# Two-layer trunk of attention, retention and gated feed-forward blocks

A Trainium2 kernel in Tile, and a series of changes to it. Each change is traced through the code, then its result is given.

The first layer mixes by attention over eight units of eight query blocks: four units with the difference of two softmaxes and four with two local heads each. The second layer mixes by retention and a gated spatial product, and each layer ends in a feed-forward network of seven block products. In the attention mixer a generator `fill` yields projection matmuls piece by piece, and `emit` draws them between the blocks' scores and weighted sums at a pace computed from `due` and `done`. Large products run as three matmuls over the high and low parts made by `split`, with sums in PSUM banks, copies on the scalar and vector engines and loads on the sync queue. Semaphores follow the order in which the code writes and reads each tile, and every SBUF or PSUM pool tag bounds how many tiles are live.

## The inputs

The reference program's inputs, by name, type and shape:

~~~text
x: float32 [1, 1024, 1024]
w_in_even: float32 [1, 1024, 3072]
lam_q1: float32 [1, 64]
lam_k1: float32 [1, 64]
lam_q2: float32 [1, 64]
lam_k2: float32 [1, 64]
diff_subln_g: float32 [1, 128]
rel_bias: float32 [1, 8, 257]
w_out_even: float32 [1, 1024, 1024]
w_in_odd: float32 [1, 1024, 2560]
ret_gn_g: float32 [1, 512]
ret_gn_b: float32 [1, 512]
sgu_ln_g: float32 [1, 512]
sgu_ln_b: float32 [1, 512]
sgu_w: float32 [1, 4, 128, 128]
sgu_b: float32 [1, 4, 128]
w_out_odd: float32 [1, 1024, 1024]
ln_mix_g: float32 [2, 1024]
ln_mix_b: float32 [2, 1024]
ffn_w_gate: float32 [2, 1024, 2816]
ffn_w_up: float32 [2, 1024, 2816]
ffn_w_down: float32 [2, 2816, 1024]
ln_ffn_g: float32 [2, 1024]
ln_ffn_b: float32 [2, 1024]
~~~

## The kernel

This version passes the check below. Parts that the changes do not touch are left out, as marked.

~~~python
import math
from contextlib import ExitStack
import numpy as np
import concourse.bass as bass
import concourse.tile as tile
from concourse import mybir
from concourse.masks import make_identity
from concourse._compat import with_exitstack
F32 = mybir.dt.float32
F32R = mybir.dt.float32r
AF = mybir.ActivationFunctionType
ALU = mybir.AluOpType
PSUM = bass.MemoryType.PSUM
DRAM = bass.MemoryType.DRAM
P = 128
D = 1024
KT = D // P
SEQ = 1024
NB = SEQ // P
DEPTH = 2
D_FF = 2816
ALPHA = (2.0 * DEPTH) ** 0.25
LAM_INIT = 0.8 - 0.6 * math.exp(0.0)
EPS = 1e-5
AHEAD = 2
NEG = -1e30
PASSES = ((0, 0), (0, 1), (1, 0))
@with_exitstack
def tile_trunk(
# ... lines 30 to 32 left out
    ln_mix_g, ln_mix_b, ffn_w_gate, ffn_w_up, ffn_w_down, ln_ffn_g, ln_ffn_b,
    c_alibi, c_decay, c_qdec, c_kdec, out,
):
    nc = tc.nc
    V, A, G, T, S = nc.vector, nc.scalar, nc.gpsimd, nc.tensor, nc.sync
    const = ctx.enter_context(tc.tile_pool(name="const", bufs=1))
    xpool = ctx.enter_context(tc.tile_pool(name="xpool", bufs=4))
    wpool = ctx.enter_context(tc.tile_pool(name="wpool", bufs=8))
    rpool = ctx.enter_context(tc.tile_pool(name="rpool", bufs=3))
    small = ctx.enter_context(tc.tile_pool(name="small", bufs=4))
    dpool = ctx.enter_context(tc.tile_pool(name="dpool", bufs=1, space=DRAM))
    mmp = ctx.enter_context(tc.tile_pool(name="mmp", bufs=2, space=PSUM))
    ident = const.tile([P, P], F32, name="ident")
    make_identity(nc, ident)
    nident = const.tile([P, P], F32R, name="nident")
    V.tensor_scalar_mul(nident, ident, -1.0)
    nhalf = const.tile([P, 4], F32, name="nhalf")
    V.memset(nhalf, -0.5)
    def mm_tile(name):
        return mmp.tile([P, 512], F32, tag="mm", name=name)
    def split(dst, src):
        A.copy(dst[:, 0], src)
        V.tensor_sub(dst[:, 1], src, dst[:, 0].bitcast(F32))
    more_w, more_r = [], []
    turn = [0, 0]
    def w_unit(name, base=False):
        n = 8 + (more_w[-1][1] if more_w else 0)
        i = 0 if base else turn[0] % n
        turn[0] += not base
        return (wpool if i < 8 else more_w[-1][0]).tile([P, 2, 512], F32R, tag="w", name=f"w_{name}")
    def raw_tile(name):
        i = turn[1] % (3 + (more_r[-1][1] if more_r else 0))
        turn[1] += 1
        return (rpool if i < 3 else more_r[-1][0]).tile([P, 1024], F32, tag="raw", name=name)
    def load_raw(view, name):
        raw = raw_tile(f"raw_{name}")
        if len(view.shape) == 3:
            a, b = view.shape[1:]
            S.dma_start(raw[:, :a * b].rearrange("p (a b) -> p a b", a=a), view)
        else:
            S.dma_start(raw[:, :view.shape[1]], view)
        return raw
    def load_w(view, name, pick=None):
        raw = load_raw(view, name)
        r = []
        for i in (0, 1):
            w = (pick or w_unit)(f"{name}_{i}")
            split(w, raw[:, i * 512:(i + 1) * 512])
            r.append(w)
        return r
    def col_w(dram, c0, name):
        return load_w(dram[:, c0:c0 + P].rearrange("(k p) f -> p k f", p=P), name)
    def col2_w(dram, c0, name, pick=None):
        r = []
        for i in (0, 1):
            r += load_w(dram[512 * i:512 * i + 512, c0:c0 + 256].rearrange("(k p) f -> p k f", p=P), f"{name}_{i}", pick)
        return r
    def gemm_T(ps, w, xh):
        n = 0
        for k in range(KT):
            for a, b in PASSES:
                T.matmul(ps, w[k // 4][:, a, (k % 4) * P:(k % 4 + 1) * P], xh[k // 4][:, k % 4, b, :],
                         start=n == 0, stop=n == 3 * KT - 1)
                n += 1
            if k < KT - 1:
                yield 0.65
    def gemm_R(ps, ws, xh, b4):
        n = 0
        for k in range(KT):
            for a, b in PASSES:
                T.matmul(ps, xh[k // 4][:, k % 4, a, b4 * P:(b4 + 1) * P],
                         ws[k // 2][:, b, (k % 2) * 256:(k % 2) * 256 + 256], start=n == 0, stop=n == 3 * KT - 1)
                n += 1
            if k < KT - 1:
                yield 0.33
    def run(gen):
        for _ in gen:
            pass
    def x_tile(name, pool=None, tag="xT"):
        return (pool or xpool).tile([P, 4, 2, 512], F32R, tag=tag, name=name)
    def new_x(name):
        return [[x_tile(f"{name}_{h}{c}") for c in (0, 1)] for h in (0, 1)]
    def row_to_x(row, xt, b4, tpool, name, tag="tr", pe=False):
        ps = tpool.tile([P, 4, P], F32, tag=tag, name=f"xt_{name}")
# ... lines 117 to 126 left out
    def ln_stats(src, n, name, st=None):
        s0, st = st, small.tile([P, n, 6], F32, tag="st", name=f"st_{name}")
# ... lines 129 to 132 left out
        mv = small.tile([P, 2], F32, tag="mv", name=f"mv_{name}")
        V.bn_aggr(mv, st.rearrange("p a b -> p (a b)"))
        rstd = small.tile([P, 1], F32, tag="rstd", name=f"rstd_{name}")
# ... lines 136 to 138 left out
    def layer_norm(row, gb, n, name, act=False, st=None):
        mv, rstd = ln_stats(row, n, name, st)
        if act:
            nm = small.tile([P, 1], F32, tag="c", name=f"nm_{name}")
# ... lines 143 to 149 left out
    def load_gb(pool, g, b, n, name):
        r = []
        for i, a in enumerate((g, b)):
            t = pool.tile([P, n], F32, tag=f"gb{i}_{n}", name=f"gb{i}_{name}")
            S.dma_start(t, a.partition_broadcast(P))
            r.append(t)
        return r
    class OutProj:
        def __init__(self, dram, res, name):
            self.dram, self.res, self.name, self.y = dram, res, name, [None, None]
            self.xo, self.w = [[], []], [[], []]
            self.o_rows = dpool.tile([KT, P, SEQ], F32, name=f"o_rows_{name}")
            self.kept = {}
        def take(self, k, h, o):
            if k < KT - 1:
                S.dma_start(self.o_rows[k, :, h * 512:(h + 1) * 512], o)
            else:
                self.kept[h] = o
# ... lines 168 to 180 left out
        def weights(self, c, nh):
            sl = slice(nh * 512, (nh + 1) * 512)
            for k in (4 * c, 4 * c + 2):
                self.w[c].append(load_w(self.dram[k * P:(k + 2) * P, sl].rearrange("(k p) f -> p k f", p=P),
                                        f"{self.name}{k}{nh}"))
# ... lines 186 to 196 left out
        def first(self):
            for nh in (0, 1):
                self.weights(0, nh)
            for h in (0, 1):
                self.split_o(0, h)
            self.part = [xpool.tile([P, 4, 1024], F32, tag="xT", name=f"part_{self.name}_{h}") for h in (0, 1)]
            for nh in (0, 1):
                sl = slice(nh * 512, (nh + 1) * 512)
                for h in (0, 1):
                    for b4 in range(4):
                        if b4 % 2 == 0:
                            xr = load_raw(self.res(4 * h + b4, sl), f"xr_{self.name}_{h}{b4}{nh}")
                        ps = yield from self.product(0, nh, h, b4)
                        V.scalar_tensor_tensor(self.part[h][:, b4, sl], xr[:, (b4 % 2) * 512:(b4 % 2 + 1) * 512], ALPHA, ps,
                                               op0=ALU.mult, op1=ALU.add)
                        yield 0.65
                    if nh == 1 and h == 0 and 0 in self.kept:
                        self.split_o(1, 0)
                if nh == 0:
                    self.weights(1, 0)
        def middle(self):
            self.weights(1, 1)
            for h in (0, 1)[len(self.xo[0]) - 1:]:
                self.split_o(1, h)
        def second(self, h, b4):
            for nh in (0, 1):
                sl = slice(nh * 512, (nh + 1) * 512)
                ps = yield from self.product(1, nh, h, b4)
                V.tensor_add(self.y[h][:, b4, sl], ps, self.part[h][:, b4, sl])
                yield 0.65
    def even_mixer():
        with ExitStack() as st:
            vp = st.enter_context(tc.tile_pool(name="e_v", bufs=11))
            qp = st.enter_context(tc.tile_pool(name="e_qk", bufs=2))
            op_ = st.enter_context(tc.tile_pool(name="e_o", bufs=2))
            sp = st.enter_context(tc.tile_pool(name="e_s", bufs=2 * AHEAD + 2))
            bp = st.enter_context(tc.tile_pool(name="e_bias", bufs=2))
            tp = st.enter_context(tc.tile_pool(name="e_t", bufs=6))
            cp = st.enter_context(tc.tile_pool(name="e_c", bufs=1))
            scp = st.enter_context(tc.tile_pool(name="e_ps", bufs=3, space=PSUM))
            trp = st.enter_context(tc.tile_pool(name="e_tr", bufs=2, space=PSUM))
            pvp = st.enter_context(tc.tile_pool(name="e_pv", bufs=1, space=PSUM))
            xT = new_x("x0")
            def load_row(t):
                row = sp.tile([P, 1024], F32, tag="s", name=f"x_{t}") if t < 6 else raw_tile(f"x_{t}")
                S.dma_start(row, x[0, t * P:(t + 1) * P, :])
                return row
            def transposed_row(t, row):
                for c in (0, 1):
                    ps = scp.tile([P, 4, P], F32, tag="sc", name=f"xps_{t}_{c}")
                    for k in range(4):
                        T.transpose(ps[:, k], row[:, (4 * c + k) * P:(4 * c + k + 1) * P], ident)
                    sl = slice((t % 4) * P, (t % 4 + 1) * P)
                    xh = xT[t // 4][c]
                    A.copy(xh[:, :, 0, sl], ps)
                    V.tensor_sub(xh[:, :, 1, sl], ps, xh[:, :, 0, sl].bitcast(F32))
# ... lines 253 to 256 left out
            def weights(n, u):
                at = seq.index((n, u))
                for m, z in seq[at:at + 2]:
                    if (m, z) not in loaded:
                        qc = 128 * z if z < 4 else 1536 + 128 * (z - 4)
                        vc = (1024 if z < 4 else 2560) + 256 * ((z % 4) // 2)
                        loaded[m, z] = col2_w(w_in, vc, f"v{z}") if m == "v" else \
                            col_w(w_in, qc + (512 if m == "k" else 0), f"{m}{z}")
                return loaded[n, u]
            def project(u):
                k2 = qp.tile([P, 2, SEQ], F32R, tag="k", name=f"k_{u}")
                q2 = [None, None]
                qks[u] = q2, k2
                def product(nm, h):
# ... lines 271 to 273 left out
                    if nm == "q":
                        q = q2[h] = qp.tile([P, 4, 512], F32R, tag="q", name=f"q_{u}_{h}", bufs=3)
# ... lines 276 to 284 left out
                def values(ts):
                    ws = weights("v", u)
                    vt = vts.setdefault(u // 2, [])
                    for t in ts:
                        ps = mm_tile("vps")
                        yield from gemm_R(ps[:, :256], ws, xT[t // 4], t % 4)
                        if u < 4:
                            if t % 2 == 0:
                                two = vp.tile([P, 2, 256], F32, tag="v", name=f"v_{u}_{t}")
                            vt.append(two[:, t % 2])
                            A.copy(vt[t], ps[:, :256])
                        else:
                            vt.append(vp.tile([P, 2, 256], F32R, tag="v", name=f"v_{u}_{t}"))
                            split(vt[t], ps[:, :256])
                        yield 0.33
                for h in (0, 1):
                    for nm in "qk":
                        yield from product(nm, h)
                    if u % 2 == 0:
                        yield from values(range(4 * h, 4 * h + 4))
            biases, oTu = {}, {}
            def begin(u):
                if u < 4:
                    bias = biases[u] = bp.tile([P, 1024], F32, tag="bias", name=f"ab_{u}")
                    S.dma_start(bias, c_alibi[u])
                    V.memset(bias[0:64, 960:1024], 8 * NEG)
                    return
                bias = biases[u] = bp.tile([P, 2, 512], F32, tag="bias", name=f"bb_{u}")
                for m in (0, 1):
                    hd = 2 * (u - 4) + m
                    rv = tp.tile([P, 256], F32, tag="rv", name=f"rv_{hd}", bufs=1)
                    row = rel_ext[hd]
                    S.dma_start(rv, bass.AP(tensor=row.tensor, offset=row.offset + 1, ap=[[1, P], [1, 256]]))
                    bt = bias[:, m]
                    clip = small.tile([P, 1], F32, tag="clip", name=f"clip_{hd}", bufs=1)
                    S.dma_start(clip, row[256:257].partition_broadcast(P))
                    V.tensor_scalar_mul(bt[:, 256:512], rv[:, ::-1], 8.0)
                    V.tensor_scalar_mul(bt[:, 0:256], clip.broadcast_to([P, 256]), 8.0)
                    V.memset(bt[0:64, 448:512], 8 * NEG)
                    V.memset(bt[64:128, 0:64], 8 * NEG)
            class Block:
                def __init__(self, u, i):
                    self.u, self.i, self.a = u, i, u < 4
                    self.j0 = 0 if self.a else max(0, i - 4)
                    self.nb = i + 1 - self.j0
                    self.L = self.nb * P
                    self.nm = f"{u}_{i}"
                    step = 4 if self.a else 2
                    self.groups = [(g, min(step, self.nb - g)) for g in range(0, self.nb, step)]
                    self.t_p, self.t_v = (0.107, 0.22) if self.a else (0.214, 0.32)
                    self.cuts = [self.L] if self.L <= (512 if self.a else 384) else [512, self.L - 512] if self.a else [self.L - 384, 384]
                    self.cost_s = 4 * sum(max(n / 2400, 0.1) for n in self.cuts)
                    self.cost_p = self.nb * (self.t_p + self.t_v) + 0.11
                def scores(self):
                    u, i, L = self.u, self.i, self.L
                    if i == 0:
                        begin(u)
                    q2, k2 = qks[u]
                    self.mx = small.tile([P, 2], F32, tag="mx", name=f"mx_{self.nm}")
                    self.sm = small.tile([P, 2], F32, tag="sm", name=f"sm_{self.nm}")
                    self.s = [sp.tile([P, 1024], F32, tag="s", name=f"s_{self.nm}_{m}") for m in (0, 1)]
                    m2 = small.tile([P, 2, 2], F32, tag="m2", name=f"m2_{self.nm}")
                    q, qb = q2[i // 4], slice(i % 4 * P, i % 4 * P + P)
                    at = 0
                    for c, n in enumerate(self.cuts):
                        kb = slice(self.j0 * P + at, self.j0 * P + at + n)
                        sc = [scp.tile([P, 512], F32, tag="sc", name=f"sc_{self.nm}_{m}_{c}") for m in (0, 1)]
                        for m in (0, 1):
                            T.matmul(sc[m][:, :n], q[:, m, qb], k2[:, m, kb], start=True, stop=False)
                        yield 2 * n / 2400
                        for m in (0, 1):
                            T.matmul(sc[m][:, :n], q[:, 2 + m, qb], k2[:, m, kb], start=False, stop=True)
                        for m in (0, 1):
                            b0 = 1024 - L + at if self.a else 512 - n if at + n == L else 64 if self.j0 == 0 and self.nb == 4 else 0
                            bias = biases[u][:, b0:b0 + n] if self.a else biases[u][:, m, b0:b0 + n]
                            V.tensor_tensor_reduce(out=self.s[m][:, at:at + n], in0=sc[m][:, :n], in1=bias, scale=1.0,
                                                   scalar=-3.0e38, op0=ALU.add, op1=ALU.max, accum_out=m2[:, m, c:c + 1])
                        at += n
                        if c + 1 < len(self.cuts):
                            yield 2 * n / 2400
                    nc_ = len(self.cuts)
                    for m in (0, 1):
                        s = self.s[m]
                        V.scalar_tensor_tensor(self.mx[:, m:m + 1], m2[:, m, 0:1], m2[:, m, nc_ - 1:nc_], eighth,
                                               op0=ALU.max, op1=ALU.mult)
                        A.activation(s[:, :L], s[:, :L], AF.Exp, bias=self.mx[:, m:m + 1], scale=0.125,
                                     accum_out=self.sm[:, m:m + 1])
                    self.rs = small.tile([P, 2], F32, tag="rs", name=f"rs_{self.nm}")
                    V.reciprocal(self.rs, self.sm)
                    if self.a:
                        c = small.tile([P, 1], F32, tag="c", name=f"c_{self.nm}")
                        V.scalar_tensor_tensor(c, self.sm[:, 0:1], nlam, self.rs[:, 1:2], op0=ALU.mult, op1=ALU.mult)
                        V.scalar_tensor_tensor(self.s[0][:, :L], self.s[1][:, :L], c, self.s[0][:, :L],
                                               op0=ALU.mult, op1=ALU.add)
                    else:
                        A.activation(self.s[0][:, :L], self.s[0][:, :L], AF.Copy, scale=self.rs[:, 0:1])
                        V.tensor_scalar_mul(self.s[1][:, :L], self.s[1][:, :L], self.rs[:, 1:2])
                    yield 2 * n / 2400
                def transposes(self, z):
                    g, n = self.groups[z]
                    ps = trp.tile([P, 4, P], F32, tag="tr", name=f"pt_{self.nm}_{z}")
                    at = 0
                    for j in range(n):
                        for m in (0,) if self.a else (0, 1):
                            T.transpose(ps[:, at], self.s[m][:, (g + j) * P:(g + j + 1) * P], ident)
                            at += 1
                    if not self.a:
                        hi, lo = (tp.tile([P, 4, P], F32R, tag="pt", name=f"pts_{self.nm}_{z}{b}") for b in (0, 1))
                        A.copy(hi[:, :at], ps[:, :at])
                        V.tensor_sub(lo[:, :at], ps[:, :at], hi[:, :at].bitcast(F32))
                        return hi, lo
                    pt = tp.tile([P, 4, P], F32, tag="pt", name=f"pts_{self.nm}_{z}")
                    if z % 2:
                        V.tensor_copy(pt[:, :at], ps[:, :at])
                    else:
                        A.copy(pt[:, :at], ps[:, :at])
                    return pt
                def weighted(self, z, pt):
                    g, n = self.groups[z]
                    if z == 0:
                        self.o = pvp.tile([P, 2, P], F32, tag="pv", name=f"pv_{self.nm}")
                    c0 = (self.u % 2) * P
                    for j in range(n):
                        v = vts[self.u // 2][self.j0 + g + j]
                        first, end = g + j == 0, g + j == self.nb - 1
                        if self.a:
                            T.matmul(self.o[:, 0], pt[:, j], v[:, c0:c0 + P], start=first, stop=end)
                        else:
                            for n, (a, b) in enumerate(PASSES):
                                T.matmul(self.o, v[:, a, c0:c0 + P], pt[b][:, 2 * j:2 * j + 2], start=first and n == 0, stop=end and n == 2)
                def scale(self):
                    osb = self.osb = tp.tile([P, P], F32, tag="osb", name=f"osb_{self.nm}", bufs=2)
                    o, rs = self.o[:, 0], self.rs
                    sq = small.tile([P, 1], F32, tag="sq", name=f"sq_{self.nm}")
                    A.activation(osb, o, AF.Square, scale=rs[:, 0:1], accum_out=sq)
                    V.tensor_scalar(sq, sq, 1.0 / P, EPS, op0=ALU.mult, op1=ALU.add)
                    G.tensor_tensor(sq, sq, nhalf[:, 0:1], op=ALU.pow)
                    V.tensor_scalar(osb, o, rs[:, 0:1], sq, op0=ALU.mult, op1=ALU.mult)
                def dst(self):
                    if self.i % 4 == 0:
                        oTu[self.u, self.i // 4] = op_.tile([P, 512], F32, tag="oT", name=f"oT_{self.nm}")
                    at = self.i % 4 * P
                    return oTu[self.u, self.i // 4][:, at:at + P]
                def taken(self):
                    if self.i % 4 == 3:
                        op.take(self.u, self.i // 4, oTu[self.u, self.i // 4])
                def out(self):
                    ps = trp.tile([P, P], F32, tag="tr", name=f"ot_{self.nm}")
                    T.transpose(ps, self.osb, ident)
                    V.tensor_scalar_mul(self.dst(), ps, g8)
                    self.taken()
                def evacuate(self):
                    dst = self.dst()
                    for m in (0, 1):
                        r = slice(m * 64, (m + 1) * 64)
                        V.tensor_copy(dst[r], self.o[r, m])
                    self.taken()
                def values(self, last):
                    G_ = len(self.groups)
                    pts = []
                    lag = 1 if self.a else 2
                    for z in range(G_ + lag):
                        if z < G_:
                            pts.append(self.transposes(z))
                            yield self.t_p * self.groups[z][1]
                        if z == G_ // 2 and last is not None and last.a:
                            last.out()
                            yield 0.107
# ... lines 453 to 464 left out
            def projections():
                for u in range(8):
                    yield from project(u)
                yield from op.first()
            fill = projections()
            due = {5: 4, 8: 5, 11: 6, 13: 7}
            for n in range(16):
# ... lines 472 to 474 left out
            lv = tp.tile([P, 4, 64], F32, tag="rv", name="lv", bufs=1)
            for j, a in enumerate((lam_q1, lam_k1, lam_q2, lam_k2)):
                S.dma_start(lv[:, j], a[0].partition_broadcast(P))
            ld = cp.tile([P, 2], F32, name="ld")
            for j in (0, 1):
                V.tensor_tensor_reduce(out=lv[:, 2 * j], in0=lv[:, 2 * j], in1=lv[:, 2 * j + 1], scale=1.0, scalar=0.0,
                                       op0=ALU.mult, op1=ALU.add, accum_out=ld[:, j:j + 1])
            A.activation(ld, ld, AF.Exp)
            nlam = cp.tile([P, 1], F32, name="nlam")
            V.tensor_sub(nlam, ld[:, 1:2], ld[:, 0:1])
            V.tensor_scalar_add(nlam, nlam, -LAM_INIT)
            g8 = cp.tile([P, 1], F32, name="g8")
            S.dma_start(g8, diff_subln_g.rearrange("a p -> p a"))
            V.tensor_scalar_mul(g8, g8, 1.0 - LAM_INIT)
            eighth = cp.tile([P, 1], F32, name="eighth")
            V.memset(eighth, -0.125)
            blocks = [Block(u, i) for u in range(8) for i in range(NB)]
            N = len(blocks)
            S_ = N + AHEAD
# ... lines 494 to 504 left out
            done, owed = 10.4, 0.0
            def emit(gens, rate):
                nonlocal owed, done
                while gens:
                    for g in list(gens):
                        cost = next(g, None)
                        if cost is None:
                            while g in gens:
                                gens.remove(g)
                            continue
                        owed += cost * rate
                        while owed > 0:
                            c = next(fill, 1e9)
                            owed -= c
                            done += c
            for t in range(S_):
                s = blocks[t] if t < N else None
                p = blocks[t - AHEAD] if 0 <= t - AHEAD < N else None
                q = blocks[t - AHEAD - 1] if 0 <= t - AHEAD - 1 < N else None
                level = max((w - done + sum(main[t:d + 1])) / (d + 1 - t) for w, d in due if d >= t)
                rate = max(level - main[t], 0) / main[t]
                v, s = [p.values(q)] if p else [], [s.scores()] * (1 if s.a else 2) if s else []
# ... lines 527 to 530 left out
    def odd_mixer(xT, zw0, res):
        with ExitStack() as st:
            p2 = st.enter_context(tc.tile_pool(name="o_2", bufs=2))
            cp = st.enter_context(tc.tile_pool(name="o_c", bufs=1))
            p1 = st.enter_context(tc.tile_pool(name="o_1", bufs=1))
            smp = st.enter_context(tc.tile_pool(name="o_ps", bufs=4, space=PSUM))
            trp = st.enter_context(tc.tile_pool(name="o_tr", bufs=2, space=PSUM))
            w_in = w_in_odd[0]
            op = OutProj(w_out_odd[0], res, "o")
            op_ = st.enter_context(tc.tile_pool(name="o_o", bufs=2))
            decay = cp.tile([P, 4, P], F32, name="decay")
            S.dma_start(decay, c_decay)
            qdec = cp.tile([P, 2, P], F32, name="qdec")
            S.dma_start(qdec, c_qdec)
            kdec = cp.tile([P, 4], F32, name="kdec")
            S.dma_start(kdec, c_kdec)
            gng = cp.tile([P, 4], F32, name="gng")
            S.dma_start(gng, ret_gn_g[0].rearrange("(h p) -> p h", p=P))
            gnb = cp.tile([P, 4], F32, name="gnb")
            S.dma_start(gnb, ret_gn_b[0].rearrange("(h p) -> p h", p=P))
            lngb = load_gb(cp, sgu_ln_g[0], sgu_ln_b[0], 512, "sgu")
            bsb = cp.tile([P, 4, P], F32, name="bsb")
            S.dma_start(bsb, sgu_b[0].partition_broadcast(P))
            wsr = p2.tile([P, 4, P], F32, tag="tmp", name="wsr")
            S.dma_start(wsr, sgu_w[0].rearrange("g t s -> t g s"))
            G.affine_select(out=wsr, in_=wsr, pattern=[[0, 4], [-1, P]], compare_op=ALU.is_ge, fill=0.0, base=0,
                            channel_multiplier=1)
            wsT = cp.tile([P, 4, P], F32, name="wsT")
            zv = p1.tile([P, NB, 512], F32, name="zv")
            def ws_transposed():
                ps = trp.tile([P, 4, P], F32, tag="tr", name="wsps")
                for g in range(4):
                    T.transpose(ps[:, g], wsr[:, g], ident)
                A.copy(wsT, ps)
                yield 0.44
# ... lines 566 to 578 left out
            def proj_T(c0, name, evac):
                w = col_w(w_in, c0, name)
                for h in (0, 1):
                    ps = mm_tile(f"{name}ps")
                    yield from gemm_T(ps, w, xT[h])
                    evac(ps, slice(h * 512, (h + 1) * 512))
                    yield 0.65
            class Retention:
                def __init__(self, p):
                    self.p = p
                def qkv(self):
                    p = self.p
                    qT = self.qT = p2.tile([P, SEQ], F32, tag="qT", name=f"oq_{p}")
                    kT = self.kT = p2.tile([P, SEQ], F32, tag="kT", name=f"ok_{p}")
                    yield from proj_T(p * P, f"oq{p}", lambda ps, sl: A.copy(qT[:, sl], ps))
                    yield from proj_T(256 + p * P, f"ok{p}", lambda ps, sl: A.copy(kT[:, sl], ps))
                    self.qd = p2.tile([P, NB, P], F32, tag="qd", name=f"qd_{p}")
                    V.tensor_mul(self.qd, qT.rearrange("p (c l) -> p c l", c=NB),
                                 qdec[:, p:p + 1, :].broadcast_to([P, NB, P]))
                    v = self.v = p2.tile([P, NB, 256], F32, tag="v", name=f"ov_{p}")
                    ws = col2_w(w_in, 512 + 256 * p, f"ov{p}")
# ... lines 600 to 604 left out
                def gates(self):
                    gt = self.gt = p1.tile([P, 2, SEQ], F32, tag="gt", name=f"og_{self.p}")
                    for z in (0, 1):
                        yield from proj_T(1024 + (2 * self.p + z) * P, f"og{self.p}{z}",
                                          lambda ps, sl, z=z: A.activation(gt[:, z, sl], ps, AF.Silu))
                def states(self):
                    p = self.p
                    kr = p1.tile([P, NB, P], F32, tag="kr", name=f"kr_{p}")
                    for g in (0, 1):
                        ps = trp.tile([P, 4, P], F32, tag="tr", name=f"krps_{p}")
# ... lines 615 to 620 left out
                    sts = self.sts = p1.tile([P, NB, P], F32, tag="sts", name=f"sts_{p}")
                    V.memset(sts[:, 0], 0.0)
                    for c in range(NB - 1):
                        ps = smp.tile([P, 2, P], F32, tag="sm", name=f"kv_{p}_{c}")
                        T.matmul(ps.rearrange("p a b -> p (a b)"), kr[:, c], self.v[:, c], start=True, stop=True)
                        for z in (0, 1):
                            r = slice(z * 64, (z + 1) * 64)
                            V.scalar_tensor_tensor(sts[r, c + 1], sts[r, c], (1.0 - 2.0 ** (-5.0 - (2 * p + z))) ** P,
                                                   ps[r, z], op0=ALU.mult, op1=ALU.add)
                        yield 0.3
                def scores(self, i):
                    z, c4 = i % 2, 4 * (i // 2)
                    h, r = 2 * self.p + z, slice(z * 64, (z + 1) * 64)
                    nm = f"{self.p}_{i}"
                    ps = smp.tile([P, 4, P], F32, tag="sm", name=f"rs_{nm}")
                    for e in range(4):
                        sl = slice((c4 + e) * P, (c4 + e + 1) * P)
                        T.matmul(ps[:, e], self.kT[r, sl], self.qT[r, sl], start=True, stop=True)
                    sT = self.sT[i] = p2.tile([P, 4, P], F32, tag="sT", name=f"sT_{nm}")
                    V.tensor_mul(sT, ps, decay[:, h:h + 1, :].broadcast_to([P, 4, P]))
                def values(self, i):
                    z, c4 = i % 2, 4 * (i // 2)
                    r = slice(z * 64, (z + 1) * 64)
                    nm = f"{self.p}_{i}"
                    po = smp.tile([P, 4, P], F32, tag="sm", name=f"ro_{nm}")
                    for e in range(4):
                        c = c4 + e
                        T.matmul(po[:, e], self.sT[i][:, e], self.v[:, c, z * P:(z + 1) * P], start=True, stop=False)
                        T.matmul(po[:, e], self.qd[r, c], self.sts[r, c], start=False, stop=True)
                    mv = small.tile([P, 4, 2], F32, tag="mv4", name=f"mv4_{nm}")
                    for e in range(4):
                        s6 = small.tile([P, 6], F32, tag="s6", name=f"s6_{nm}_{e}")
                        V.bn_stats(s6, po[:, e])
                        V.bn_aggr(mv[:, e], s6)
                    rstd = small.tile([P, 4], F32, tag="rstd4", name=f"rstd4_{nm}")
                    V.tensor_scalar_add(rstd, mv[:, :, 1], EPS)
                    G.tensor_tensor(rstd, rstd, nhalf, op=ALU.pow)
                    orow = self.orow[i] = p2.tile([P, 4, P], F32, tag="orow", name=f"orow_{nm}")
                    for e in range(4):
                        V.tensor_scalar(orow[:, e], po[:, e], mv[:, e, 0:1], rstd[:, e:e + 1],
                                        op0=ALU.subtract, op1=ALU.mult)
                def out(self, i):
                    z, c4 = i % 2, 4 * (i // 2)
                    h = 2 * self.p + z
                    pt = trp.tile([P, 4, P], F32, tag="tr", name=f"rt_{self.p}_{i}")
                    for e in range(4):
                        T.transpose(pt[:, e], self.orow[i][:, e], ident)
                    sl = slice(c4 * P, (c4 + 4) * P)
                    dst = self.oT[z][:, sl]
                    V.tensor_scalar(dst, pt.rearrange("p a b -> p (a b)"), gng[:, h:h + 1], gnb[:, h:h + 1],
# ... lines 671 to 673 left out
                def heads(self):
                    self.sT, self.orow = {}, {}
                    yield from self.states()
                    self.oT = [op_.tile([P, SEQ], F32, tag="oT", name=f"oTr_{self.p}{z}") for z in (0, 1)]
# ... lines 678 to 687 left out
            def mix(g):
                uT = uTs[g] = p2.tile([P, SEQ], F32, tag="uT", name=f"uT_{g}")
                yield from proj_T(1536 + g * P, f"u{g}", lambda ps, sl: A.activation(uT[:, sl], ps, AF.Gelu_apprx_tanh))
            def mixed(g):
                oT = op_.tile([P, SEQ], F32, tag="oT", name=f"oTm_{g}")
                for h in (0, 1):
                    ps = smp.tile([P, 4, P], F32, tag="sm", name=f"mix_{g}_{h}")
                    for n in range(4):
                        T.matmul(ps[:, n], zv[:, 4 * h + n, g * P:(g + 1) * P], wsT[:, g], start=True, stop=True)
                    tmp = p2.tile([P, 4, P], F32, tag="tmp", name=f"mixs_{g}_{h}")
                    V.tensor_add(tmp, ps, bsb[:, g:g + 1, :].broadcast_to([P, 4, P]))
                    sl = slice(h * 512, (h + 1) * 512)
                    V.tensor_mul(oT[:, sl], tmp.rearrange("p a b -> p (a b)"), uTs[g][:, sl])
                    op.take(4 + g, h, oT[:, sl])
                    yield 0.85
            def weave(main, fill, rate):
                owed = 0.0
                for gen in main:
                    for cost in gen:
# ... lines 707 to 726 left out
    def rest(layer, op, ahead=None):
        NF = D_FF // P
        last = ahead is None
        mix_rows = dpool.tile([NB, P, 1024], F32, name=f"mix_rows{layer}")
        NP = NF // 2
        h_ops = dpool.tile([7, NP, P, 512], F32, name=f"h_ops{layer}")
        d_ops = dpool.tile([2, NP, P, 1024], F32, name=f"d_ops{layer}")
        scratch = None if ahead is None else dpool.tile([NB, P, 1024], F32, name="scratch")
        with ExitStack() as st:
            ypool = st.enter_context(tc.tile_pool(name=f"y{layer}", bufs=2))
            y = op.y = [ypool.tile([P, 4, 1024], F32, tag="y", name=f"ym{layer}_{h}") for h in (0, 1)]
            more_r.append((st.enter_context(tc.tile_pool(name=f"fr{layer}", bufs=1)), 1))
            accp = st.enter_context(tc.tile_pool(name=f"facc{layer}", bufs=4, space=PSUM))
            trp = st.enter_context(tc.tile_pool(name=f"ftr{layer}", bufs=2, space=PSUM))
            X = [None] * 8
            def product(ps, w, i, first=True, more=False):
                n = 0
                for k in range(4):
                    for a, b in PASSES:
                        T.matmul(ps, w[:, a, k * P:(k + 1) * P], X[i][:, k, b, :], start=first and n == 0,
                                 stop=n == 11, skip_group_check=more or not first)
                        n += 1
            def kf(t):
                return t.rearrange("p (k f) -> p k f", k=4)
            def operand(src, i, nm):
                u = w_unit(f"{nm}_{i}")
                split(u.rearrange("p z (k f) -> p z k f", k=4), src)
                return u
            def start(dram, p, nm):
                r0, r1 = (kf(load_raw(dram[512 * i:512 * i + 512, 256 * p:256 * p + 256]
                                      .rearrange("(k p) f -> p k f", p=P), f"{nm}_{i}")) for i in (0, 1))
                return r0, r1, operand(r0[:, :, :P], 1, nm), operand(r1[:, :, :P], 2, nm)
            def first_two(m, nm):
                bx = accp.tile([P, 512], F32, tag="acc", name=f"bx_{nm}")
                product(bx, m[2], 1, more=True)
                bz = mm_tile(f"bz_{nm}")
                product(bz, m[3], 2)
                return bx, bz
            def others(m, banks, c, cp, nm):
# ... lines 766 to 770 left out
                s1 = cp.tile([P, 512], F32, tag="s1", name=f"s1_{nm}", bufs=1)
                s2 = cp.tile([P, 512], F32, tag="s2", name=f"s2_{nm}", bufs=1)
# ... lines 773 to 787 left out
                bw = accp.tile([P, 512], F32, tag="acc", name=f"bw_{nm}")
# ... lines 789 to 793 left out
            def down_ops(p):
                r = [load_raw(ffn_w_down[layer][(2 * p + i) * P:(2 * p + i + 1) * P, :], f"dr{layer}_{p}_{i}") for i in (0, 1)]
                wa0, wb0, wa1, wb1 = r[0][:, :512], r[0][:, 512:], r[1][:, :512], r[1][:, 512:]
                V.tensor_add(wb1, wb0, wb1)
                V.tensor_sub(wb0, wa0, wb0)
                V.tensor_sub(wa0, wb1, wa0)
                V.tensor_sub(wa1, wa1, wa0)
                for i in (0, 1):
                    S.dma_start(d_ops[i, p], r[i])
            wg, wu = ffn_w_gate[layer], ffn_w_up[layer]
            with ExitStack() as sa:
                tpool = sa.enter_context(tc.tile_pool(name=f"fT{layer}", bufs=3))
                cp = sa.enter_context(tc.tile_pool(name=f"fc{layer}", bufs=1))
                with ExitStack() as sl:
                    gp = sl.enter_context(tc.tile_pool(name=f"fg{layer}", bufs=1))
                    tr = sl.enter_context(tc.tile_pool(name=f"ftr_{layer}", bufs=2))
                    gb = load_gb(gp, ln_mix_g[layer], ln_mix_b[layer], 1024, f"mix{layer}")
                    X[1], X[2], X[6] = (x_tile(f"xs{layer}_{i}", tpool, "T") for i in (1, 2, 6))
                    for h in (0, 1):
                        for b4 in range(4):
# ... lines 814 to 826 left out
                            else:
                                t1, t4 = y[0][:, b4, :512], y[0][:, b4, 512:]
                                V.tensor_sub(t1, row[:, :512], t1)
                                t2 = tr.tile([P, 512], F32, tag="t2", name=f"t2_{nm}")
                                V.tensor_sub(t2, row[:, 512:], t1)
                                V.tensor_sub(t4, t2, t4)
                                t3 = tr.tile([P, 512], F32, tag="t3", name=f"t3_{nm}")
# ... lines 834 to 842 left out
                with ExitStack() as sl:
                    cp2 = sl.enter_context(tc.tile_pool(name=f"fcc{layer}", bufs=1))
                    more_w.append((sl.enter_context(tc.tile_pool(name=f"fw{layer}", bufs=4)), 4))
                    for p in range(NF // 2):
                        c0 = (cp2 if p % 2 else cp).tile([P, 2, 512], F32, tag="c0", name=f"c0_{layer}_{p}")
                        cy = ypool.tile([P, 6, 512], F32, tag="y", name=f"cy_{layer}_{p}")
# ... lines 849 to 871 left out
            with ExitStack() as sl:
                hp = sl.enter_context(tc.tile_pool(name=f"fh{layer}", bufs=11))
                gp = sl.enter_context(tc.tile_pool(name=f"fgg{layer}", bufs=1))
                more_w.append((sl.enter_context(tc.tile_pool(name=f"fww{layer}", bufs=6)), 6))
                gb = load_gb(gp, ln_ffn_g[layer], ln_ffn_b[layer], 1024, f"ffn{layer}")
                y = [ypool.tile([P, 4, 1024], F32, tag="y", name=f"yf_{layer}_{h}") for h in (0, 1)]
# ... lines 878 to 882 left out
                def rows_done(h, b4):
                    yt = y[h][:, b4]
                    t = 4 * h + b4
                    layer_norm(yt, gb, 2, f"f{layer}{h}{b4}", act=h == 1, st=None if h else st0[b4])
                    if last:
                        S.dma_start(out[0, t * P:(t + 1) * P, :], yt)
                    else:
                        S.dma_start(scratch[t], yt)
                def transposed(h, b4):
                    for c in (0, 1) if not last else ():
                        row_to_x(y[h][:, b4, c * 512:(c + 1) * 512], xn[h][c], b4, trp, f"f{layer}{h}{b4}{c}", pe=h == 1)
                def sum_up(i, b4, ps):
                    def first(h, c):
                        yt = y[h][:, b4, c]
                        V.scalar_tensor_tensor(yt, yt, ALPHA, ps, op0=ALU.mult, op1=ALU.add)
                    def more(h, c, op=V.tensor_add):
                        yt = y[h][:, b4, c]
                        op(yt, yt, ps)
# ... lines 901 to 911 left out
                    elif i == 2:
                        more(0, ca)
                        st0[b4] = small.tile([P, 6], F32, tag="s6", name=f"st0_{layer}_{b4}")
# ... lines 915 to 922 left out
                for i in (1, 5, 6, 3, 7, 2, 4):
# ... lines 924 to 932 left out
                    for q in range(0, NP, 2):
# ... lines 934 to 936 left out
                        for j in range(n):
                            ht = spare.pop() if spare else hp.tile([P, 2, 512], F32R, tag="h", name=f"h{layer}_{i}_{q + j}")
# ... lines 939 to 945 left out
                    if fresh:
                        bank[side] = [accp.tile([P, 512], F32, tag="acc", name=f"pd_{layer}_{i}_{b4}") if side else
                                      mm_tile(f"pd_{layer}_{i}_{b4}") if b4 < 2 else
                                      trp.tile([P, 512], F32, tag="tr", name=f"pd_{layer}_{i}_{b4}") for b4 in range(4)]
# ... lines 950 to 952 left out
                    def part(k, b4):
                        for n, (a, b) in enumerate(PASSES):
                            T.matmul(bank[side][b4], hs[k][:, a, b4 * P:(b4 + 1) * P], ds[k][:, b],
                                     start=fresh and k == 0 and n == 0, stop=k == NP - 1 and n == 2, skip_group_check=True)
# ... lines 957 to 982 left out
_INS = ['x', 'w_in_even', 'lam_q1', 'lam_k1', 'lam_q2', 'lam_k2', 'diff_subln_g', 'rel_bias', 'w_out_even',
        'w_in_odd', 'ret_gn_g', 'ret_gn_b', 'sgu_ln_g', 'sgu_ln_b', 'sgu_w', 'sgu_b', 'w_out_odd',
        'ln_mix_g', 'ln_mix_b', 'ffn_w_gate', 'ffn_w_up', 'ffn_w_down', 'ln_ffn_g', 'ln_ffn_b']
_OUTS = [((1, 1024, 1024), 'float32')]
# ... lines 987 to 997 left out
def kernel(**inputs):
# ... lines 999 to 1005 left out
    for name, a in given.items():
        arrays[f"in_{name}_dram"] = a
        args.append(nc.dram_tensor(f"in_{name}_dram", a.shape, mybir.dt.from_np(a.dtype), kind="ExternalInput").ap())
    for i, (shape, dtype) in enumerate(_OUTS):
        dt = mybir.dt.from_np(np.dtype(dtype))
        args.append(nc.dram_tensor(f"out_{i}_dram", shape, dt, kind="ExternalOutput").ap())
# ... lines 1012 to 1016 left out
~~~

## The check

Each version is built for the chip and then run in the instruction-level simulator with its race detector on. The run must end, and the outputs must be finite and agree with the reference within bounds. A version can fail by a data race (a PSUM bank conflict among them), a semaphore race, a deadlock, NaN or inf, wrong values, a read of memory that it has not written, or a refusal by the build. The simulator fills memory that was never written with NaN and refuses most reads of bytes that still belong to an earlier tile. Tile gives a tile its slot at its first write; tiles of one tag take their slots in the order in which the code first writes them, while other ready work may be reordered; a deadlock over slots is found when the kernel is built.

## Change 1, to the kernel above

~~~diff
--- before.py
+++ after.py
@@ -40,14 +40,16 @@
     wpool = ctx.enter_context(tc.tile_pool(name="wpool", bufs=8))
     rpool = ctx.enter_context(tc.tile_pool(name="rpool", bufs=3))
     small = ctx.enter_context(tc.tile_pool(name="small", bufs=4))
+    small.tile([P, 1], F32, tag="pad", name="pad")
     dpool = ctx.enter_context(tc.tile_pool(name="dpool", bufs=1, space=DRAM))
     mmp = ctx.enter_context(tc.tile_pool(name="mmp", bufs=2, space=PSUM))
+    nhalf = const.tile([P, 8], F32, name="nhalf")
+    V.memset(nhalf[:, 0:4], -0.5)
+    V.memset(nhalf[:, 4:8], -0.125)
     ident = const.tile([P, P], F32, name="ident")
     make_identity(nc, ident)
     nident = const.tile([P, P], F32R, name="nident")
     V.tensor_scalar_mul(nident, ident, -1.0)
-    nhalf = const.tile([P, 4], F32, name="nhalf")
-    V.memset(nhalf, -0.5)
     def mm_tile(name):
         return mmp.tile([P, 512], F32, tag="mm", name=name)
     def split(dst, src):
@@ -316,10 +318,8 @@
                     row = rel_ext[hd]
                     S.dma_start(rv, bass.AP(tensor=row.tensor, offset=row.offset + 1, ap=[[1, P], [1, 256]]))
                     bt = bias[:, m]
-                    clip = small.tile([P, 1], F32, tag="clip", name=f"clip_{hd}", bufs=1)
-                    S.dma_start(clip, row[256:257].partition_broadcast(P))
                     V.tensor_scalar_mul(bt[:, 256:512], rv[:, ::-1], 8.0)
-                    V.tensor_scalar_mul(bt[:, 0:256], clip.broadcast_to([P, 256]), 8.0)
+                    V.tensor_scalar_mul(bt[:, 0:256], rv[:, 255:256].broadcast_to([P, 256]), 8.0)
                     V.memset(bt[0:64, 448:512], 8 * NEG)
                     V.memset(bt[64:128, 0:64], 8 * NEG)
             class Block:
@@ -365,7 +365,7 @@
                     nc_ = len(self.cuts)
                     for m in (0, 1):
                         s = self.s[m]
-                        V.scalar_tensor_tensor(self.mx[:, m:m + 1], m2[:, m, 0:1], m2[:, m, nc_ - 1:nc_], eighth,
+                        V.scalar_tensor_tensor(self.mx[:, m:m + 1], m2[:, m, 0:1], m2[:, m, nc_ - 1:nc_], nhalf[:, 4:5],
                                                op0=ALU.max, op1=ALU.mult)
                         A.activation(s[:, :L], s[:, :L], AF.Exp, bias=self.mx[:, m:m + 1], scale=0.125,
                                      accum_out=self.sm[:, m:m + 1])
@@ -475,7 +475,7 @@
             lv = tp.tile([P, 4, 64], F32, tag="rv", name="lv", bufs=1)
             for j, a in enumerate((lam_q1, lam_k1, lam_q2, lam_k2)):
                 S.dma_start(lv[:, j], a[0].partition_broadcast(P))
-            ld = cp.tile([P, 2], F32, name="ld")
+            ld = small.tile([P, 2], F32, tag="rs", name="ld")
             for j in (0, 1):
                 V.tensor_tensor_reduce(out=lv[:, 2 * j], in0=lv[:, 2 * j], in1=lv[:, 2 * j + 1], scale=1.0, scalar=0.0,
                                        op0=ALU.mult, op1=ALU.add, accum_out=ld[:, j:j + 1])
@@ -486,8 +486,6 @@
             g8 = cp.tile([P, 1], F32, name="g8")
             S.dma_start(g8, diff_subln_g.rearrange("a p -> p a"))
             V.tensor_scalar_mul(g8, g8, 1.0 - LAM_INIT)
-            eighth = cp.tile([P, 1], F32, name="eighth")
-            V.memset(eighth, -0.125)
             blocks = [Block(u, i) for u in range(8) for i in range(NB)]
             N = len(blocks)
             S_ = N + AHEAD
@@ -502,7 +500,7 @@
                         due.append((total, 8 * u + 4 * h + AHEAD - 1))
             due.append((total + 38, S_ - 1))
             due = [d for d in due if d[1] >= 0]
-            done, owed = 10.4, 0.0
+            done, owed = 10.4 + 16 * 0.33, 0.0
             def emit(gens, rate):
                 nonlocal owed, done
                 while gens:
@@ -644,9 +642,11 @@
                     nm = f"{self.p}_{i}"
                     po = smp.tile([P, 4, P], F32, tag="sm", name=f"ro_{nm}")
                     for e in range(4):
-                        c = c4 + e
-                        T.matmul(po[:, e], self.sT[i][:, e], self.v[:, c, z * P:(z + 1) * P], start=True, stop=False)
-                        T.matmul(po[:, e], self.qd[r, c], self.sts[r, c], start=False, stop=True)
+                        T.matmul(po[:, e], self.sT[i][:, e], self.v[:, c4 + e, z * P:(z + 1) * P], start=e == 0, stop=False,
+                                 skip_group_check=True)
+                    for e in range(4):
+                        T.matmul(po[:, e], self.qd[r, c4 + e], self.sts[r, c4 + e], start=False, stop=e == 3,
+                                 skip_group_check=True)
                     mv = small.tile([P, 4, 2], F32, tag="mv4", name=f"mv4_{nm}")
                     for e in range(4):
                         s6 = small.tile([P, 6], F32, tag="s6", name=f"s6_{nm}_{e}")
@@ -654,7 +654,7 @@
                         V.bn_aggr(mv[:, e], s6)
                     rstd = small.tile([P, 4], F32, tag="rstd4", name=f"rstd4_{nm}")
                     V.tensor_scalar_add(rstd, mv[:, :, 1], EPS)
-                    G.tensor_tensor(rstd, rstd, nhalf, op=ALU.pow)
+                    G.tensor_tensor(rstd, rstd, nhalf[:, 0:4], op=ALU.pow)
                     orow = self.orow[i] = p2.tile([P, 4, P], F32, tag="orow", name=f"orow_{nm}")
                     for e in range(4):
                         V.tensor_scalar(orow[:, e], po[:, e], mv[:, e, 0:1], rstd[:, e:e + 1],
~~~

The diff folds `eighth` into a wider `nhalf`, replaces `clip` by `rv[:, 255:256]`, moves `ld`, regroups the `po` matmuls and raises the starting `done`. Two things are to be checked: whether each `po[:, e]` sums exactly its two products with `start` set only at `e == 0`, and whether `done` matches the work drawn from `fill`, so every projection precedes the `scores` that need it.

`po` is `[P, 4, P]` in F32, 2,048 bytes per partition, so one PSUM bank. The matmul at `e == 0` has `start` set and clears the written bits of that whole bank. The Trainium skill's PSUM page says that a matmul without the flag overwrites where the bit is clear and adds where it is set. Slices 1 to 3 therefore overwrite, each `qd` and `sts` product adds once, and every slice sums two products.

The loop `for n in range(16)` still draws sixteen steps of 0.65, or 10.4, while `done` starts at 15.68. Unit 0 costs 41.92 and unit 1's first `q` and `k` products 5.2 each, so that `k` half ends at 52.32. Reaching it in steps 0 to 7 beside 15.6 of block work needs 7.19 per step.

With the inflated `done` the steepest due in steps 0 to 6, unit 1's first half (52.4 by step 6), is met with only about 47 really drawn, and in step 7 `total + 38` asks about 6.8. Step 8 begins with about 50 drawn, inside the `k` product (47.12 to 52.32). `scores` of block 0 of unit 1 then reads `k2[:, m, kb]` of `k_1`, whose columns no earlier line has written.

Verdict: it reads memory that it has not written, or goes out of bounds.

Result: the version read memory that it had not written, or went out of bounds.

~~~text
RuntimeError: Attempt to read data for sbuf tensor k_1_866 (id: 103) accessed memory that's uninitialized
~~~

## Change 2, to the kernel above

~~~diff
--- before.py
+++ after.py
@@ -40,14 +40,16 @@
     wpool = ctx.enter_context(tc.tile_pool(name="wpool", bufs=8))
     rpool = ctx.enter_context(tc.tile_pool(name="rpool", bufs=3))
     small = ctx.enter_context(tc.tile_pool(name="small", bufs=4))
+    small.tile([P, 1], F32, tag="pad", name="pad")
     dpool = ctx.enter_context(tc.tile_pool(name="dpool", bufs=1, space=DRAM))
     mmp = ctx.enter_context(tc.tile_pool(name="mmp", bufs=2, space=PSUM))
+    nhalf = const.tile([P, 8], F32, name="nhalf")
+    V.memset(nhalf[:, 0:4], -0.5)
+    V.memset(nhalf[:, 4:8], -0.125)
     ident = const.tile([P, P], F32, name="ident")
     make_identity(nc, ident)
     nident = const.tile([P, P], F32R, name="nident")
     V.tensor_scalar_mul(nident, ident, -1.0)
-    nhalf = const.tile([P, 4], F32, name="nhalf")
-    V.memset(nhalf, -0.5)
     def mm_tile(name):
         return mmp.tile([P, 512], F32, tag="mm", name=name)
     def split(dst, src):
@@ -316,10 +318,8 @@
                     row = rel_ext[hd]
                     S.dma_start(rv, bass.AP(tensor=row.tensor, offset=row.offset + 1, ap=[[1, P], [1, 256]]))
                     bt = bias[:, m]
-                    clip = small.tile([P, 1], F32, tag="clip", name=f"clip_{hd}", bufs=1)
-                    S.dma_start(clip, row[256:257].partition_broadcast(P))
                     V.tensor_scalar_mul(bt[:, 256:512], rv[:, ::-1], 8.0)
-                    V.tensor_scalar_mul(bt[:, 0:256], clip.broadcast_to([P, 256]), 8.0)
+                    V.tensor_scalar_mul(bt[:, 0:256], rv[:, 255:256].broadcast_to([P, 256]), 8.0)
                     V.memset(bt[0:64, 448:512], 8 * NEG)
                     V.memset(bt[64:128, 0:64], 8 * NEG)
             class Block:
@@ -365,7 +365,7 @@
                     nc_ = len(self.cuts)
                     for m in (0, 1):
                         s = self.s[m]
-                        V.scalar_tensor_tensor(self.mx[:, m:m + 1], m2[:, m, 0:1], m2[:, m, nc_ - 1:nc_], eighth,
+                        V.scalar_tensor_tensor(self.mx[:, m:m + 1], m2[:, m, 0:1], m2[:, m, nc_ - 1:nc_], nhalf[:, 4:5],
                                                op0=ALU.max, op1=ALU.mult)
                         A.activation(s[:, :L], s[:, :L], AF.Exp, bias=self.mx[:, m:m + 1], scale=0.125,
                                      accum_out=self.sm[:, m:m + 1])
@@ -468,14 +468,14 @@
                 yield from op.first()
             fill = projections()
             due = {5: 4, 8: 5, 11: 6, 13: 7}
-            for n in range(16):
+            for n in range(32):
                 next(fill)
                 if n in due:
                     transposed_row(due[n], rows[due[n]])
             lv = tp.tile([P, 4, 64], F32, tag="rv", name="lv", bufs=1)
             for j, a in enumerate((lam_q1, lam_k1, lam_q2, lam_k2)):
                 S.dma_start(lv[:, j], a[0].partition_broadcast(P))
-            ld = cp.tile([P, 2], F32, name="ld")
+            ld = small.tile([P, 2], F32, tag="rs", name="ld")
             for j in (0, 1):
                 V.tensor_tensor_reduce(out=lv[:, 2 * j], in0=lv[:, 2 * j], in1=lv[:, 2 * j + 1], scale=1.0, scalar=0.0,
                                        op0=ALU.mult, op1=ALU.add, accum_out=ld[:, j:j + 1])
@@ -486,8 +486,6 @@
             g8 = cp.tile([P, 1], F32, name="g8")
             S.dma_start(g8, diff_subln_g.rearrange("a p -> p a"))
             V.tensor_scalar_mul(g8, g8, 1.0 - LAM_INIT)
-            eighth = cp.tile([P, 1], F32, name="eighth")
-            V.memset(eighth, -0.125)
             blocks = [Block(u, i) for u in range(8) for i in range(NB)]
             N = len(blocks)
             S_ = N + AHEAD
@@ -502,7 +500,7 @@
                         due.append((total, 8 * u + 4 * h + AHEAD - 1))
             due.append((total + 38, S_ - 1))
             due = [d for d in due if d[1] >= 0]
-            done, owed = 10.4, 0.0
+            done, owed = 10.4 + 16 * 0.33, 0.0
             def emit(gens, rate):
                 nonlocal owed, done
                 while gens:
@@ -644,9 +642,11 @@
                     nm = f"{self.p}_{i}"
                     po = smp.tile([P, 4, P], F32, tag="sm", name=f"ro_{nm}")
                     for e in range(4):
-                        c = c4 + e
-                        T.matmul(po[:, e], self.sT[i][:, e], self.v[:, c, z * P:(z + 1) * P], start=True, stop=False)
-                        T.matmul(po[:, e], self.qd[r, c], self.sts[r, c], start=False, stop=True)
+                        T.matmul(po[:, e], self.sT[i][:, e], self.v[:, c4 + e, z * P:(z + 1) * P], start=e == 0, stop=False,
+                                 skip_group_check=True)
+                    for e in range(4):
+                        T.matmul(po[:, e], self.qd[r, c4 + e], self.sts[r, c4 + e], start=False, stop=e == 3,
+                                 skip_group_check=True)
                     mv = small.tile([P, 4, 2], F32, tag="mv4", name=f"mv4_{nm}")
                     for e in range(4):
                         s6 = small.tile([P, 6], F32, tag="s6", name=f"s6_{nm}_{e}")
@@ -654,7 +654,7 @@
                         V.bn_aggr(mv[:, e], s6)
                     rstd = small.tile([P, 4], F32, tag="rstd4", name=f"rstd4_{nm}")
                     V.tensor_scalar_add(rstd, mv[:, :, 1], EPS)
-                    G.tensor_tensor(rstd, rstd, nhalf, op=ALU.pow)
+                    G.tensor_tensor(rstd, rstd, nhalf[:, 0:4], op=ALU.pow)
                     orow = self.orow[i] = p2.tile([P, 4, P], F32, tag="orow", name=f"orow_{nm}")
                     for e in range(4):
                         V.tensor_scalar(orow[:, e], po[:, e], mv[:, e, 0:1], rstd[:, e:e + 1],
~~~

The diff draws 32 steps from `fill` before the blocks with a higher starting `done`, folds `eighth` into `nhalf`, replaces `clip` by `rv[:, 255:256]`, moves `ld` and regroups the `po` matmuls. Two things are to be checked: whether the added `next(fill)` steps find their operands and slots and match `done`, and whether `rv[:, 255:256]` equals the clipped value `row[256]` on every partition.

The first sixteen steps, 0.65 each, are unit 0's first `q` and `k` products. The next sixteen come from `values(range(0, 4))`: seven yields of 0.33 in `gemm_R` and one after the copy, so t = 0 and t = 1 finish in one `two` tile, the first of eleven `vp` slots. They read column blocks 0 and 1 of `xT[0]`, which those products already read whole. The keys of `due` end at 13, so the row transposes stay put. Drawn cost is 10.4 + 5.28, exactly `done`.

`rv[p, j]` is `row[1 + p + j]`, so `rv[p, 255]` is `row[256 + p]`. In the kernel above, distances 129 to 255 are read as `row[257]` to `row[383]` in the neighbouring block and as `row[256]` one block farther. One bias per distance makes these entries equal, so every partition holds the clipped value.

In `po`, `start` at `e == 0` clears the bank's written bits; the other first products overwrite and the four second ones add. `ld` holds one of four `rs` slots until `nlam` is formed, and `nhalf[:, 4:5]` is -0.125.

Verdict: it passes the check.

Result: the version passed the check.

## Change 3, to the kernel above

~~~diff
--- before.py
+++ after.py
@@ -332,7 +332,7 @@
                     step = 4 if self.a else 2
                     self.groups = [(g, min(step, self.nb - g)) for g in range(0, self.nb, step)]
                     self.t_p, self.t_v = (0.107, 0.22) if self.a else (0.214, 0.32)
-                    self.cuts = [self.L] if self.L <= (512 if self.a else 384) else [512, self.L - 512] if self.a else [self.L - 384, 384]
+                    self.cuts = [self.L] if self.L <= 512 else [384, 256] if self.L == 640 else [512, self.L - 512]
                     self.cost_s = 4 * sum(max(n / 2400, 0.1) for n in self.cuts)
                     self.cost_p = self.nb * (self.t_p + self.t_v) + 0.11
                 def scores(self):
~~~

The diff changes `self.cuts` so that scores up to 512 columns form one piece and 640 columns split into 384 and 256, leaving the `b0` formula and bias tables alone. Two things are to be checked: whether the local heads' single 512-column piece reads bias columns with only its own block's masks, and whether their 384-column piece at `b0` reads the bias for its own distances.

For a local head `begin` fills `bt` columns 0 to 255 with the clipped bias, columns 256 to 511 with the reversed `rv`, and masks `bt[64:128, 0:64]` for the far edge of a five-block window. Block 3 has four key blocks, so L = 512 and the new `cuts` is one piece. `at + n == L` holds, which gives `b0` = 512 - 512 = 0. The old first piece of 128 columns took `b0` = 64, past the mask. Now queries 64 to 127 of block 3 add `8 * NEG` to keys 0 to 63, which they should see.

Blocks 4 to 7 have L = 640, cut into 384 and 256. The first piece ends at 384, so `b0` is 0 and it reads table columns 0 to 383. Its last 128 columns are the key block two behind, at distances of 129 or more, which need the clipped value. The table holds `row[256 + p - kk]` there, so every key with kk > p gets the bias of a distance below 128: query 0 gets 127 wrong keys. The softmax weights of the queries with such keys change without any error. The second piece, at `b0` = 256, is right.

Verdict: it gives wrong values.

Result: the version gave wrong values.

~~~text
output 0 (1, 1024, 1024): relative error 3.396e-02 (under 2e-2 is asked for); farthest at (0, 921, 31): -0.5821633338928223 for -0.9395034313201904
~~~
